# A change to a kernel

A Trainium2 kernel in raw Bass for eight cores. Each change is traced through the code before it is run; then its result is given, and at the end why.

## The reference

~~~python
import jax, jax.numpy as jnp
from jax import lax
import numpy as np
D_MODEL = 1024
BATCH = 16
SEQ = 2048
DEPTH = 2
D_MIX = D_MODEL
HEAD_DIM = 64
ATTN_WIDTH = D_MIX // 2
N_ATTN_HEADS = ATTN_WIDTH // HEAD_DIM
GCONV_WIDTH = D_MIX // 4
CCONV_WIDTH = D_MIX - ATTN_WIDTH - GCONV_WIDTH
DILATED_PAIRS = ((128, 1), (512, 4), (2048, 16))
ATTN_BLOCK = 128
GCONV_K = 3
CCONV_K = 31
D_FF = 11 * D_MODEL // 4
IN_SPLITS = (ATTN_WIDTH, ATTN_WIDTH, ATTN_WIDTH,
             GCONV_WIDTH, GCONV_WIDTH, GCONV_WIDTH,
             CCONV_WIDTH, CCONV_WIDTH)
D_IN = sum(IN_SPLITS)
RMS_EPS = 1e-6
LN_EPS = 1e-5
kernel_name = "hybrid_dilated_attn_gconv_conformer_macaron"
def rms_norm(x, g):
    xf = x.astype(jnp.float32)
    y = xf * lax.rsqrt(jnp.mean(xf * xf, axis=-1, keepdims=True) + RMS_EPS)
    return (y * g.astype(jnp.float32)).astype(x.dtype)
def layer_norm(x, g, b):
    xf = x.astype(jnp.float32)
    mu = jnp.mean(xf, axis=-1, keepdims=True)
    var = jnp.mean(jnp.square(xf - mu), axis=-1, keepdims=True)
    y = (xf - mu) * lax.rsqrt(var + LN_EPS)
    return (y * g.astype(jnp.float32) + b.astype(jnp.float32)).astype(x.dtype)
def swiglu(h, wg, wu, wd):
    return (jax.nn.silu(h @ wg) * (h @ wu)) @ wd
def causal_depthwise_conv(u, w):
    kw, c = w.shape
    return lax.conv_general_dilated(
        u, w[:, None, :], window_strides=(1,), padding=[(kw - 1, 0)],
        dimension_numbers=('NWC', 'WIO', 'NWC'), feature_group_count=c)
def alibi_slopes(n_heads):
    return jnp.exp2(-8.0 * jnp.arange(1, n_heads + 1, dtype=jnp.float32) / n_heads)
def dilated_branch(q, k, v, dil, n_steps, slopes):
    b, s, h, e = q.shape
    blk = ATTN_BLOCK
    L = s // dil
    nb = -(-L // blk)
    Lp = nb * blk
    def strided(t):
        return t.reshape(b, L, dil, h, e).transpose(0, 2, 3, 1, 4)
    qb = jnp.pad(strided(q), ((0, 0), (0, 0), (0, 0), (0, Lp - L), (0, 0)))
    qb = qb.reshape(b, dil, h, nb, blk, e)
    def band(t):
        tp = jnp.pad(t, ((0, 0), (0, 0), (0, 0), (blk, Lp - L), (0, 0)))
        prev = tp[:, :, :, :Lp].reshape(b, dil, h, nb, blk, e)
        cur = tp[:, :, :, blk:].reshape(b, dil, h, nb, blk, e)
        return jnp.concatenate([prev, cur], axis=4)
    kb = band(strided(k))
    vb = band(strided(v))
    scores = jnp.einsum('brhnqe,brhnke->brhnqk', qb, kb).astype(jnp.float32) * (e ** -0.5)
    qi = jnp.arange(blk)[:, None]
    kj = jnp.arange(2 * blk)[None, :]
    steps = qi - kj + blk
    key_pos = jnp.arange(nb)[:, None, None] * blk - blk + kj[None]
    valid = (steps >= 0) & (steps <= n_steps) & (key_pos >= 0)
    bias = -slopes[:, None, None, None] * (steps * dil).astype(jnp.float32)
    scores = jnp.where(valid, scores + bias, -jnp.inf)
    lse = jax.nn.logsumexp(scores, axis=-1)
    p = jnp.exp(scores - lse[..., None]).astype(v.dtype)
    o = jnp.einsum('brhnqk,brhnke->brhnqe', p, vb)
    o = o.reshape(b, dil, h, Lp, e)[:, :, :, :L].transpose(0, 3, 1, 2, 4).reshape(b, s, h, e)
    lse = lse.reshape(b, dil, h, Lp)[..., :L].transpose(0, 3, 1, 2).reshape(b, s, h)
    return o, lse
def dilated_attention(q, k, v):
    slopes = alibi_slopes(q.shape[2])
    outs, lses = [], []
    for window, dil in DILATED_PAIRS:
        o, l = dilated_branch(q, k, v, dil, window // dil, slopes)
        outs.append(o)
        lses.append(l)
    wts = jax.nn.softmax(jnp.stack(lses, axis=0), axis=0)
    return jnp.sum(wts[..., None].astype(q.dtype) * jnp.stack(outs, axis=0), axis=0)
def hybrid_mixer(h, w_in, w_out, gconv_w, cconv_w, cconv_b, cln_g, cln_b):
    b, s, _ = h.shape
    z = h @ w_in
    q, k, v, g_b, g_c, g_x, c_val, c_gate = jnp.split(
        z, list(np.cumsum(IN_SPLITS)[:-1]), axis=-1)
    def heads(t):
        return t.reshape(b, s, N_ATTN_HEADS, HEAD_DIM)
    y_attn = dilated_attention(heads(q), heads(k), heads(v)).reshape(b, s, ATTN_WIDTH)
    y_gconv = g_b * causal_depthwise_conv(g_c * g_x, gconv_w)
    u = c_val * jax.nn.sigmoid(c_gate)
    u = causal_depthwise_conv(u, cconv_w) + cconv_b
    y_cconv = jax.nn.silu(layer_norm(u, cln_g, cln_b))
    return jnp.concatenate([y_attn, y_gconv, y_cconv], axis=-1) @ w_out
def setup_inputs(seed: int = 0) -> dict:
    key = jax.random.key(seed)
    ks = jax.random.split(key, 20)
    f32 = jnp.float32
    def nrm(k, shape, fan_in):
        return jax.random.normal(k, shape, f32) * (fan_in ** -0.5)
    def gain(k, shape):
        return 1.0 + 0.01 * jax.random.normal(k, shape, f32)
    return {
        "x": jax.random.normal(ks[0], (BATCH, SEQ, D_MODEL), f32),
        "w_in": nrm(ks[1], (DEPTH, D_MODEL, D_IN), D_MODEL),
        "w_out": nrm(ks[2], (DEPTH, D_MIX, D_MODEL), D_MIX),
        "gconv_w": nrm(ks[3], (DEPTH, GCONV_K, GCONV_WIDTH), GCONV_K),
        "cconv_w": nrm(ks[4], (DEPTH, CCONV_K, CCONV_WIDTH), CCONV_K),
        "cconv_b": 0.01 * jax.random.normal(ks[5], (DEPTH, CCONV_WIDTH), f32),
        "cln_g": gain(ks[6], (DEPTH, CCONV_WIDTH)),
        "cln_b": 0.01 * jax.random.normal(ks[7], (DEPTH, CCONV_WIDTH), f32),
        "ffn1_wg": nrm(ks[8], (DEPTH, D_MODEL, D_FF), D_MODEL),
        "ffn1_wu": nrm(ks[9], (DEPTH, D_MODEL, D_FF), D_MODEL),
        "ffn1_wd": nrm(ks[10], (DEPTH, D_FF, D_MODEL), D_FF),
        "ffn2_wg": nrm(ks[11], (DEPTH, D_MODEL, D_FF), D_MODEL),
        "ffn2_wu": nrm(ks[12], (DEPTH, D_MODEL, D_FF), D_MODEL),
        "ffn2_wd": nrm(ks[13], (DEPTH, D_FF, D_MODEL), D_FF),
        "norm_ffn1": gain(ks[14], (DEPTH, D_MODEL)),
        "norm_mix": gain(ks[15], (DEPTH, D_MODEL)),
        "norm_ffn2": gain(ks[16], (DEPTH, D_MODEL)),
        "norm_final": gain(ks[17], (D_MODEL,)),
    }
def reference(x, w_in, w_out, gconv_w, cconv_w, cconv_b, cln_g, cln_b,
              ffn1_wg, ffn1_wu, ffn1_wd, ffn2_wg, ffn2_wu, ffn2_wd,
              norm_ffn1, norm_mix, norm_ffn2, norm_final):
    for l in range(DEPTH):
        x = x + 0.5 * swiglu(rms_norm(x, norm_ffn1[l]), ffn1_wg[l], ffn1_wu[l], ffn1_wd[l])
        x = x + hybrid_mixer(rms_norm(x, norm_mix[l]), w_in[l], w_out[l], gconv_w[l],
                             cconv_w[l], cconv_b[l], cln_g[l], cln_b[l])
        x = x + 0.5 * swiglu(rms_norm(x, norm_ffn2[l]), ffn2_wg[l], ffn2_wu[l], ffn2_wd[l])
    return rms_norm(x, norm_final)
~~~

## The kernel

This version passes the check below. Parts that the changes do not touch are left out, as marked.

~~~python
import contextlib
import numpy as np
import concourse.bass as bass
import concourse.mybir as mybir
from concourse.bass_utils import run_bass_kernel_spmd
F32 = mybir.dt.float32
BF16 = mybir.dt.bfloat16
ALU = mybir.AluOpType
AF = mybir.ActivationFunctionType
D = 1024
S = 2048
DFF = 2816
DIN = 2816
NCH = 8
NFC = 22
NT = 4
TS = 512
N_CORES = 8
SEQ_PER_CORE = 2
PL = 100
# ... lines 21 to 26 left out
class Prog:
# ... lines 28 to 33 left out
    def op(self, eng, fn, reads=(), writes=(), dma_key=None, nd=1):
        o = _Op()
        o.idx = len(self.ops)
        o.eng = eng
        o.fn = fn
# ... lines 39 to 75 left out
    def emit(self, nc, final_wait_ops=()):
# ... lines 77 to 87 left out
        with contextlib.ExitStack() as st:
            sems = {e: st.enter_context(nc.semaphore("s_" + e)) for e in COMPUTE}
            dsems = {k: st.enter_context(nc.semaphore("d_" + str(k))) for k in self.dma_counts}
# ... lines 91 to 94 left out
            def run_stream(ename, eobj):
                waited = {}
                for o in streams.get(ename, []):
                    need = {}
                    for d in o.deps:
                        do = ops[d]
                        if do.is_dma:
                            sem, val, k = dsems[do.key], 16 * do.count, ("d", do.key)
                        else:
                            if self._skip(do, ename):
                                continue
                            sem, val, k = sems[do.eng], do.sigidx, ("c", do.eng)
                        if need.get(k, (None, 0))[1] < val:
                            need[k] = (sem, val)
                    for k, (sem, val) in need.items():
                        if waited.get(k, 0) >= val:
                            continue
                        waited[k] = val
                        eobj.wait_ge(sem, val)
                    ins = o.fn(eobj)
# ... lines 115 to 117 left out
                    elif o.signal:
                        ins.then_inc(sems[o.eng], 1)
# ... lines 120 to 124 left out
            def _(e):
                run_stream("sp", e)
            @block.tensor
            def _(e):
                run_stream("pe", e)
            @block.scalar
            def _(e):
                run_stream("act", e)
            @block.vector
            def _(e):
                run_stream("dve", e)
            @block.gpsimd
            def _(e):
                run_stream("pool", e)
def build_program(nseq, layers):
# ... lines 140 to 155 left out
    K = 1024
    ABYTES = 172 * K
    H_o, R_o, Y_o, SB0 = 64 * K, 96 * K, 96 * K, 128 * K
    with contextlib.ExitStack() as st:
        sb = lambda n, s, d: st.enter_context(nc.sbuf_tensor(n, s, d))
        A = sb("A", [128, ABYTES // 2], BF16)
        WS = [sb("WS%d" % i, [128, 8, 128], F32) for i in range(NWS)]
        WB = [sb("WB%d" % i, [128, 8, 128], BF16) for i in range(NWB)]
        PAR = sb("PAR", [128, NPAR], F32)
        BIASB = sb("BIASB", [128, 12, 256], BF16)
        HALO = sb("HALO", [128, 4], BF16)
        IDF = sb("IDF", [128, 160], F32)
        IDB = sb("IDB", [128, 128], BF16)
        ONEB = sb("ONEB", [128, 128], BF16)
        ONEF = sb("ONEF", [128, 128], F32)
# ... lines 171 to 176 stand in the diff
        def rb(off, n):
            return A[:, off // 2: off // 2 + n]
        def rf(off, n):
            return A[:, off // 2: off // 2 + 2 * n].bitcast(F32)
        def ps(b):
            return ["P%d" % b]
        X = rf(0, NT * NCH * TS).rearrange("p (n c t) -> p n c t", n=NT, c=NCH)
        H = rb(H_o, NT * NCH * TS).rearrange("p (n c t) -> p n c t", n=NT, c=NCH)
        def xs(c, tt, n=1):
            return rg((tt * NCH + c) * 2 * K, 2 * K * n)
        def hs_(c, tt, n=1):
            return rg(H_o + (tt * NCH + c) * K, K * n)
        def tsl(tt):
            return slice(tt * TS, (tt + 1) * TS)
# ... lines 191 to 197 left out
        def emission(P, plan):
            cnt = {"sg": 0, "zb": 0, "e": 0, "pt": 0, "ev": 0, "fb": 0, "cb": 0}
            def nxt(k, n):
                v = cnt[k] % n
                cnt[k] += 1
                return v
            P.op("sp", lambda e: e.dma_start(out=PAR[:], in_=par_d), writes=["PAR"], dma_key="cPAR")
            P.op("sp", lambda e: e.dma_start(out=IDF[:], in_=ident_d), writes=["IDF"], dma_key="cIDF")
# ... lines 206 to 211 stand in the diff
                i = q
                P.op("sp", lambda e, q=q, i=i: e.dma_start(
                    out=WS[i][:].rearrange("p a b -> p (a b)"), in_=mask_d[:, q * 1024:(q + 1) * 1024]),
                    writes=["WS%d" % i], dma_key="WS%d" % i)
                P.op("pool", lambda e, q=q, i=i: e.tensor_copy(
                    out=BIASB[:, q * 4:(q + 1) * 4, :],
                    in_=WS[i][:].rearrange("p a b -> p (a b)").rearrange("p (t c) -> p t c", t=4)),
                    reads=["WS%d" % i], writes=["BIASB"])
            def wload(n):
                src, nk = plan[n]
# ... lines 222 to 236 left out
            bg = []
            def bg_step(n=1):
                for _ in range(n):
                    if bg:
                        bg.pop(0)()
            def bg_drain():
                bg_step(len(bg))
            def norm_tiles(gcol0, tiles, final=None, folds="dve"):
# ... lines 245 to 264 left out
                def scale(tt, c, si):
                    dst = H[:, tt, c, :] if final is None else X[:, tt, c, :]
# ... lines 267 to 280 left out
                nop = lambda: None
                return (a["q"] + a["f"] + b["q"][0:2] + a["t"] + [b["q"][2]] + a["r"] + [b["q"][3], a["s"][0], b["f"][0], a["s"][1], b["f"][1],
                        a["s"][2], b["f"][2], a["s"][3], b["f"][3]] + a["s"][4:] + [nop, nop] + b["t"] + [nop, nop] + b["r"] + b["s"])
            def ffn(l, which, gcol0, after, early):
                Wg, Wu, Wd = wg_d[which][l], wu_d[which][l], wd_d[which][l]
                for half in range(2):
# ... lines 287 to 289 left out
                    for fc in range(NFC):
                        jg = wtile(Wg[fc], 8)
# ... lines 292 to 316 left out
                    for dc in range(NCH):
                        js = [wtile(Wd[dc, :, 0:8, :], 8), wtile(Wd[dc, :, 8:16, :], 8), wtile(Wd[dc, :, 16:22, :], 6)]
                        for tl, tt in enumerate(tiles):
                            by = 4 + nxt("ev", 2)
                            for pc_ in range(3):
# ... lines 322 to 330 left out
                                    areads += rg(R_o + (fc * 1024 + tl * TS) * 2, TS * 2)
                                P.op("pe", mmd, reads=["WB%d" % js[pc_]] + areads, writes=ps(by))
                            P.op("dve", lambda e, by=by, dc=dc, tt=tt: e.scalar_tensor_tensor(
                                out=X[:, tt, dc, :], in0=PS[by], scalar=0.5, in1=X[:, tt, dc, :],
# ... lines 335 to 341 stand in the diff
                    for c in range(NCH):
                        i = e.matmul(PS[b], lhsT=WB[j][:, c, :], rhs=H[:, tt, c, :], start=(c == 0), stop=(c == NCH - 1))
                    return i
                P.op("pe", mm, reads=["WB%d" % j] + hs_(0, tt, NCH), writes=ps(b))
            def yoff(yc, tt):
                return Y_o + (yc * S + tt * TS) * 2
            CT_o = 96 * K
            GDG_o = 100 * K
            U_o = (101 * K, 105 * K)
            GT_o = (116 * K, 118 * K)
            GB_o = (109 * K, 170 * K)
            DGC_o = (144 * K, 146 * K)
            V_o = (128 * K, 136 * K)
            UR_o = (148 * K, 32 * K)
            URW = 2080
            V = [rf(o, S) for o in V_o]
            UR = [rb(o, 4 * URW).rearrange("p (g x) -> p g x", g=4) for o in UR_o]
            def gconv_setup(l, j, ct_o=CT_o, gdg_o=GDG_o, gx_o=GT_o, gb_o=GB_o):
                pc = l * PL + 24 + j * 3
                DG = rb(gdg_o, 3 * 128).rearrange("p (k m) -> p k m", k=3)
                P.op("pool", lambda e: e.memset(HALO[:, 2 * j:2 * j + 2], 0.0), writes=["HALO%d" % j])
                P.op("dve", lambda e: e.tensor_tensor(
                    out=DG, in0=IDF[:, 0:128].unsqueeze(1).to_broadcast([128, 3, 128]),
# ... lines 365 to 384 left out
                def conv(tt, b):
                    go = gb_o[tt % len(gb_o)]
                    to = ct_o + (tt % 2) * 2 * K
                    T = rb(to, TS + 2)
                    def cv(e):
                        for k in range(3):
                            i = e.matmul(PS[b], lhsT=DG[:, k, :], rhs=T[:, k:k + TS], start=(k == 0), stop=(k == 2))
                        return i
                    P.op("pe", cv, reads=rg(gdg_o, 768) + rg(to, 2 * TS + 4), writes=ps(b))
                    yo = yoff(4 + j, tt)
                    P.op("dve", lambda e: e.tensor_tensor(out=rb(yo, TS), in0=PS[b], in1=rf(go, TS), op=ALU.mult),
                         reads=ps(b) + rg(go, 2 * K), writes=rg(yo, TS * 2))
                return x, c, g, conv
            def cconv_setup(l, j):
                pc = l * PL + 30 + j * 32
                pb = l * PL + 94 + j
                DG = rb(DGC_o[j], 1024).rearrange("p (a m) -> p a m", m=32)
                P.op("dve", lambda e: e.tensor_tensor(
                    out=DG, in0=IDF[:, 128:160].unsqueeze(1).to_broadcast([128, 32, 32]),
                    in1=PAR[:, pc:pc + 32].unsqueeze(2).to_broadcast([128, 32, 32]), op=ALU.mult),
                    reads=["IDF", "PAR"], writes=rg(DGC_o[j], 2 * K))
                U = rb(U_o[j], S)
                def gate(tt, jw, b):
                    go = GT_o[tt % 2]
                    zproj(jw, tt, b)
                    P.op("act", lambda e: e.activation(out=rf(go, TS), in_=PS[b], func=AF.Tanh, scale=0.5),
                         reads=ps(b), writes=rg(go, 2 * K))
                def val(tt, jw, b):
                    go = GT_o[tt % 2]
                    zproj(jw, tt, b)
# ... lines 415 to 432 stand in the diff
                            for g in range(4):
                                i = e.matmul(PS[b][32 * g:32 * g + 32, :], lhsT=DG[:, g * 8 + q, :],
# ... lines 435 to 457 stand in the diff
                    P.op("pool", lambda e: e.tensor_tensor(out=RSC[:, tsl(tt)], in0=rf(so[0], TS), in1=rf(so[1], TS), op=ALU.add),
                         reads=rg(so[0], 2 * K) + rg(so[1], 2 * K), writes=rr)
                def stats(tt):
                    mr, rr = rg(MEAN_o + tt * 2 * K, 2 * K), rg(RSC_o + tt * 2 * K, 2 * K)
                    for b, src, sr in ((4, MEAN, mr), (5, RSC, rr)):
                        P.op("pe", lambda e, b=b, src=src: e.matmul(PS[b], lhsT=ONEF[:], rhs=src[:, tsl(tt)], start=True, stop=True),
# ... lines 464 to 470 stand in the diff
                         reads=mr, writes=rg(mo, 2 * K))
                    P.op("dve", lambda e: e.scalar_tensor_tensor(out=RSC[:, tsl(tt)], in0=PS[5], scalar=1.0 / 256, in1=rf(mo, TS),
                                                                 op0=ALU.mult, op1=ALU.subtract),
                         reads=ps(5) + rg(mo, 2 * K), writes=rr)
                def rs():
                    r = rg(RSC_o, 8 * K)
                    P.op("act", lambda e: e.activation(out=RSC, in_=RSC, func=AF.Ln, scale=1.0, bias=EPS[:, 1:2]), reads=r + ["EPS"], writes=r)
                    P.op("act", lambda e: e.activation(out=RSC, in_=RSC, func=AF.Exp, scale=-0.5), reads=r, writes=r)
                def apply(h, j):
                    t = slice(h * 1024, (h + 1) * 1024)
                    no = NRM_o[(2 * h + j) % 2]
                    NR = rf(no, 1024)
                    nr = rg(no, 4 * K)
                    P.op("dve", lambda e: e.tensor_tensor(out=NR, in0=V[j][:, t], in1=MEAN[:, t], op=ALU.subtract),
                         reads=rg(V_o[j] + h * 4 * K, 4 * K) + rg(MEAN_o + h * 4 * K, 4 * K), writes=nr)
                    P.op("dve", lambda e: e.tensor_tensor(out=NR, in0=NR, in1=RSC[:, t], op=ALU.mult),
                         reads=nr + rg(RSC_o + h * 4 * K, 4 * K), writes=nr)
                    yo = yoff(6 + j, 2 * h)
                    P.op("act", lambda e: e.activation(out=rb(yo, 1024), in_=NR, func=AF.Silu, bias=PAR[:, pbb + j:pbb + j + 1],
                                                       scale=PAR[:, pg + j:pg + j + 1]),
# ... lines 491 to 504 stand in the diff
                r, b = i // nb, i % nb
                if dil == 1:
                    return view[:, b * 128:(b + n) * 128]
                return view.rearrange("p (m r) -> p r m", r=dil)[:, r, b * 128:(b + n) * 128]
# ... lines 509 to 514 stand in the diff
                res = []
                state = {}
                def group(which, tt):
# ... lines 518 to 530 stand in the diff
                return res
# ... lines 532 to 538 stand in the diff
                def trs(e):
                    for k in range(8):
                        i = e.transpose(out=psb[:, k * 128:(k + 1) * 128], in_=tokset(VT, o, half * 8 + k), identity=IDB[:])
                    return i
                rd = rg(vo + half * 2 * K, 2 * K) if o == 0 else rg(vo, 4 * K)
                P.op("pe", trs, reads=rd + ["IDB"], writes=ps(b))
                P.op("act", lambda e: e.copy(out=VOB[slot].rearrange("p b (x f) -> p b x f", f=64)[:, :, 0:4:3, :],
                                             in_=psb.rearrange("p (b a f) -> p b a f", a=2, f=64)),
                     reads=ps(b), writes=rg(VO_o + 4 * K * slot, 4 * K))
            def attention(l, projs, fillers, late):
                units = []
                for t in range(4):
                    units.append((2, t, [(4 * t + j, 128) for j in range(4)], True))
                for r in range(4):
                    for p in range(2):
                        units.append((1, r, [(4 * r + 2 * p, 256), (4 * r + 2 * p + 1, 256 if p == 0 else 128)], p == 1))
# ... lines 555 to 601 stand in the diff
                    o, quad, blocks, last = units[u]
                    g0 = 6 * hp + 2 * (2 - o)
# ... lines 604 to 620 stand in the diff
                        for pi in sorted({st_[1] for st_ in steps}):
                            rd += rg(PT_o + 2 * K * pi, 2 * K)
                        for sl in sorted({(g0 + st_[0] // 8) % 4 for st_ in steps}):
                            rd += rg(VO_o + 4 * K * sl, 4 * K)
                        P.op("pe", f, reads=rd, writes=ps(4 + a))
                    if not last:
                        return
                    for a in range(2):
                        src = PS[4 + a]
                        sl = rg(ND_o[a], 8 * K)
                        if o == 2:
                            dst = ND[a].rearrange("p (m r) -> p r m", r=16)[:, 4 * quad:4 * quad + 4, :]
                            src = src.rearrange("p (r m) -> p r m", r=4)
                            P.op("dve", lambda e, dst=dst, src=src: e.tensor_copy(out=dst, in_=src), reads=ps(4 + a), writes=sl)
                            continue
                        if o == 1:
                            dst = ND[a].rearrange("p (m r) -> p r m", r=4)[:, quad, :]
                        else:
                            dst = ND[a][:, tsl(quad)]
# ... lines 640 to 644 left out
                def finish(hp, quad):
# ... lines 646 to 650 left out
                    def ln(a):
                        dst, src = (R_[0:64, :], ND[0][64:128, t]) if a == 0 else (R_[64:128, :], ND[1][0:64, t])
                        P.op("act", lambda e: e.activation(out=dst, in_=src, func=AF.Ln), reads=nr[a], writes=rr)
                    def ex():
                        P.op("act", lambda e: e.activation(out=R_, in_=R_, func=AF.Exp, scale=-1.0), reads=rr, writes=rr)
                    def mul():
                        for a in range(2):
                            rows = slice(64 * a, 64 * a + 64)
# ... lines 659 to 665 stand in the diff
                scores(1)
                for n in range(80):
                    hp, u = n // 20, n % 20
                    values(n)
                    while u == 19 and fin:
                        fin.pop(0)()
# ... lines 672 to 678 left out
                    if u in side and hp + side[u][0] < 4:
                        transposes(hp + side[u][0], side[u][1])
                    for fn in late.get(n, ()):
                        fn()
            def mixer(l, after):
                Win = w_in_d[l]
                for tt in (2, 3):
# ... lines 686 to 714 stand in the diff
                    cc[j][0](2, wts[j][0], zb())
                    if j == 0:
                        gconv(0, cb())
                    bg_step(2)
                    cc[j][1](2, wts[j][1], zb())
                    if j == 0:
# ... lines 721 to 761 stand in the diff
                    if k == 0 and tt > 0:
                        st1["f"][3](tt - 1, 6 + nxt("fb", 2))
# ... lines 764 to 773 stand in the diff
                        jw = wtile(Wout[dc], 8)
                        for tt in (2 * half, 2 * half + 1):
                            b = nxt("zb", 4)
                            def mm(e, jw=jw, b=b, tt=tt):
# ... lines 778 to 791 left out
                bg_drain()
# ... lines 793 to 800 left out
            def program():
                order = [(s, l, k) for s in range(nseq) for l in layers for k in range(3)]
                goff = (0, 8, 16)
                def tail(s, tiles, nexts):
                    steps = norm_tiles(2 * PL, tiles, final=lambda tt: store_x(s, tt))
# ... lines 806 to 815 left out
                for n, (s, l, k) in enumerate(order):
                    if n + 1 < len(order) and order[n + 1][0] == s:
                        _, l2, k2 = order[n + 1]
# ... lines 819 to 833 left out
        _, plan = emission(Prog(), [])
        P = Prog()
        finals, _ = emission(P, plan)
        P.emit(nc, final_wait_ops=finals)
# ... lines 838 to 863 left out
    for tid in range(12):
# ... lines 865 to 880 left out
    nb = x.shape[0]
# ... lines 882 to 892 left out
~~~

## The check

Each version is built for the chip and then run in the instruction-level simulator with its race detector on. The run must end, and the outputs must be finite and agree with the reference within bounds. A version can fail by a data race, a semaphore race, a deadlock, NaN or inf, wrong values, a read of memory that it has not written, or a refusal by the build. The simulator fills memory that was never written with NaN and refuses most reads of bytes that still belong to an earlier tile.

## Change 1, to the kernel above

~~~diff
--- before.py
+++ after.py
@@ -171,6 +171,7 @@
         EPS = sb("EPS", [128, 2], F32)
         PSUM = st.enter_context(nc.psum_tensor("psum", [128, 8, TS], F32))
         PS = [PSUM[:, i, :] for i in range(8)]
+        us_d = [nc.dram_tensor("ushift%d" % j, [128, 2080], BF16, kind="Internal").ap() for j in range(2)]
         xsp_d = nc.dram_tensor("xspill", [2, 128, NCH, TS], F32, kind="Internal").ap()
         def rg(off, nbytes):
             return ["R%d" % g for g in range(off // 1024, (off + nbytes - 1) // 1024 + 1)]
@@ -206,6 +207,10 @@
             P.op("pool", lambda e: e.tensor_copy(out=IDB[:], in_=IDF[:, 0:128]), reads=["IDF"], writes=["IDB"])
             P.op("pool", lambda e: e.memset(ONEB[:], 1.0), writes=["ONEB"])
             P.op("pool", lambda e: e.memset(ONEF[:], 1.0), writes=["ONEF"])
+            P.op("pool", lambda e: e.memset(rb(128 * K, 32), 0.0), writes=rg(128 * K, 64))
+            for j in range(2):
+                P.op("sp", lambda e, j=j: e.dma_start(out=us_d[j][:, 0:31], in_=rb(128 * K, 31)), reads=rg(128 * K, 62),
+                     writes=["US%d_0" % j], dma_key="US%d_0" % j)
             P.op("pool", lambda e: e.memset(EPS[:, 0:1], RMS_EPS), writes=["EPS"])
             P.op("pool", lambda e: e.memset(EPS[:, 1:2], LN_EPS), writes=["EPS"])
             for q in range(3):
@@ -335,7 +340,7 @@
                                 op0=ALU.mult, op1=ALU.add),
                                 reads=ps(by) + xs(dc, tt), writes=xs(dc, tt))
                             if dc > 0 or tl > 0:
-                                bg_step(2)
+                                bg_step(3)
                     bg_drain()
             def zproj(j, tt, b):
                 def mm(e):
@@ -415,18 +420,17 @@
                     P.op("dve", lambda e: e.scalar_tensor_tensor(out=U[:, tsl(tt)], in0=rf(go, TS), scalar=1.0, in1=PS[b],
                                                                  op0=ALU.add, op1=ALU.mult),
                          reads=ps(b) + rg(go, 2 * K), writes=rg(U_o[j] + tt * K, K))
-                def pads():
-                    P.op("pool", lambda e: e.memset(UR[j][:, :, 0:32], 0.0),
-                         writes=rg(UR_o[j], 8 * URW) + ["UR%d_%d" % (j, t) for t in range(NT)])
-                def shift(tt):
+                def shift(h):
+                    ur = ["UR%d_%d" % (j, h)]
+                    P.op("sp", lambda e: e.dma_start(out=us_d[j][:, 31 + h * 1024:31 + (h + 1) * 1024], in_=U[:, h * 1024:(h + 1) * 1024]),
+                         reads=rg(U_o[j] + 2 * h * K, 2 * K), writes=["US%d_%d" % (j, h)], dma_key="US%d_%d" % (j, h))
+                    lo, hi = (0, 1052) if h == 0 else (1052, 2076)
                     def f(e):
-                        r = []
-                        for d in range(4):
-                            for g in range(4):
-                                r.append(e.dma_start(out=UR[j][32 * d:32 * d + 32, g, 31 - d + tt * TS:31 - d + (tt + 1) * TS],
-                                                     in_=U[32 * g:32 * g + 32, tsl(tt)]))
-                        return r
-                    P.op("sp", f, reads=rg(U_o[j] + tt * K, K), writes=["UR%d_%d" % (j, tt)], dma_key="UR%d_%d" % (j, tt), nd=16)
+                        return [e.dma_start(out=UR[j][:, g, lo:hi],
+                                            in_=bass.AP(us_d[j].tensor, 32 * g * URW + lo, [[1, 4], [URW, 32], [1, hi - lo]]))
+                                for g in range(4)]
+                    P.op("sp", f, reads=["US%d_0" % j, "US%d_%d" % (j, h)], writes=ur + (rg(UR_o[j], 8 * URW) if h == 0 else []),
+                         dma_key="UR%d_%d" % (j, h), nd=4)
                 def conv(tt, b):
                     def cv(e):
                         for q in range(8):
@@ -435,23 +439,23 @@
                                              rhs=UR[j][:, g, tt * TS + 4 * q:tt * TS + 4 * q + TS],
                                              start=(q == 0), stop=(q == 7), skip_group_check=True)
                         return i
-                    P.op("pe", cv, reads=rg(DGC_o[j], 2 * K) + rg(UR_o[j], 8 * URW) + ["UR%d_%d" % (j, t) for t in range(tt + 1)],
+                    P.op("pe", cv, reads=rg(DGC_o[j], 2 * K) + rg(UR_o[j], 8 * URW) + ["UR%d_%d" % (j, t) for t in range(tt // 2 + 1)],
                          writes=ps(b))
                     P.op("act", lambda e: e.activation(out=V[j][:, tsl(tt)], in_=PS[b], func=AF.Identity,
                                                        bias=PAR[:, pb:pb + 1], scale=1.0),
                          reads=ps(b) + ["PAR"], writes=rg(V_o[j] + tt * 2 * K, 2 * K))
-                return gate, val, pads, shift, conv
+                return gate, val, shift, conv
             def cconv_ln(l):
                 pg = l * PL + 96
                 pbb = l * PL + 98
-                MEAN_o, RSC_o, SQV_o, NRM_o = 32 * K, 40 * K, 148 * K, (101 * K, 105 * K)
+                MEAN_o, RSC_o, SQV_o, NRM_o = 48 * K, 56 * K, 166 * K, (101 * K, 105 * K)
                 MEAN, RSC = rf(MEAN_o, S), rf(RSC_o, S)
                 def sums(tt):
                     vr = [rg(V_o[j] + tt * 2 * K, 2 * K) for j in range(2)]
                     mr, rr = rg(MEAN_o + tt * 2 * K, 2 * K), rg(RSC_o + tt * 2 * K, 2 * K)
                     P.op("pool", lambda e: e.tensor_tensor(out=MEAN[:, tsl(tt)], in0=V[0][:, tsl(tt)], in1=V[1][:, tsl(tt)], op=ALU.add),
                          reads=vr[0] + vr[1], writes=mr)
-                    so = [SQV_o + (2 * (tt % 2) + j) * 2 * K for j in range(2)]
+                    so = [SQV_o + j * 2 * K for j in range(2)]
                     for j in range(2):
                         P.op("act", lambda e, j=j: e.activation(out=rf(so[j], TS), in_=V[j][:, tsl(tt)], func=AF.Square),
                              reads=vr[j], writes=rg(so[j], 2 * K))
@@ -464,7 +468,7 @@
                              reads=sr + ["ONEF"], writes=ps(b))
                 def moments(tt):
                     mr, rr = rg(MEAN_o + tt * 2 * K, 2 * K), rg(RSC_o + tt * 2 * K, 2 * K)
-                    mo = SQV_o + (tt % 2) * 4 * K
+                    mo = NRM_o[0] + (tt % 2) * 2 * K
                     P.op("dve", lambda e: e.tensor_scalar(out=MEAN[:, tsl(tt)], in0=PS[4], scalar1=1.0 / 256, scalar2=None, op0=ALU.mult),
                          reads=ps(4), writes=mr)
                     P.op("act", lambda e: e.activation(out=rf(mo, TS), in_=MEAN[:, tsl(tt)], func=AF.Square),
@@ -491,14 +495,13 @@
                          reads=nr + ["PAR"], writes=rg(yo, 2 * K))
                 return sums, stats, moments, rs, apply
             DILS = (1, 4, 16)
-            QKV_o = (49 * K, 32 * K)
-            RC_o = 44 * K
+            QKV_o = (32 * K, 48 * K)
+            RC_o = 168 * K
             ND_o = (128 * K, 136 * K)
             VO_o, PT_o = 144 * K, 160 * K
             ND = [rf(o, S) for o in ND_o]
-            RC = rf(RC_o, 1024)
             VOB = [rb(VO_o + 4 * K * i, 2048).rearrange("p (b w) -> p b w", w=256) for i in range(4)]
-            PT = [rb(PT_o + 2 * K * i, 1024).rearrange("p (a w) -> p a w", a=2) for i in range(4)]
+            PT = [rb(PT_o + 2 * K * i, 1024).rearrange("p (k w) -> p k w", k=2) for i in range(4)]
             def tokset(view, o, i, n=1):
                 dil = DILS[o]
                 nb = 16 // dil
@@ -509,6 +512,10 @@
             def vones():
                 for i in range(4):
                     P.op("pool", lambda e, i=i: e.memset(VOB[i][:, :, 64:192], 1.0), writes=rg(VO_o + 4 * K * i, 4 * K))
+            def qzeros(i):
+                for a in range(2):
+                    P.op("pool", lambda e, a=a: e.memset(rb(QKV_o[i] + 4 * K * a, S)[64 - 64 * a:128 - 64 * a, :], 0.0),
+                         writes=rg(QKV_o[i] + 4 * K * a, 4 * K))
             def projections(l, hp):
                 Win = w_in_d[l]
                 base = QKV_o[hp % 2]
@@ -518,13 +525,19 @@
                     if tt == 0:
                         state["w"] = wtile(Win[4 * which + hp], 8)
                     b = 6 + nxt("fb", 2)
-                    off = base + which * 4 * K
-                    dst = rb(off, S)[:, tsl(tt)]
+                    off = base + (0, 8 * K, 12 * K)[which]
                     zproj(state["w"], tt, b)
-                    if tt % 2 == 0:
-                        P.op("act", lambda e: e.copy(out=dst, in_=PS[b]), reads=ps(b), writes=rg(off + tt * K, K))
-                    else:
-                        P.op("dve", lambda e: e.tensor_copy(out=dst, in_=PS[b]), reads=ps(b), writes=rg(off + tt * K, K))
+                    eng = "act" if tt % 2 == 0 else "dve"
+                    for a in range(2 if which == 0 else 1):
+                        if which == 0:
+                            rows = slice(64 * a, 64 * a + 64)
+                            dst, src, wr = rb(off + 4 * K * a, S)[rows, tsl(tt)], PS[b][rows, :], rg(off + 4 * K * a + tt * K, K)
+                        else:
+                            dst, src, wr = rb(off, S)[:, tsl(tt)], PS[b], rg(off + tt * K, K)
+                        if eng == "act":
+                            P.op("act", lambda e, dst=dst, src=src: e.copy(out=dst, in_=src), reads=ps(b), writes=wr)
+                        else:
+                            P.op("dve", lambda e, dst=dst, src=src: e.tensor_copy(out=dst, in_=src), reads=ps(b), writes=wr)
                 for which in (2, 1, 0):
                     for tt in range(NT):
                         res.append(lambda which=which, tt=tt: group(which, tt))
@@ -532,7 +545,7 @@
             def transposes(hp, g):
                 o, half = 2 - g // 2, g % 2
                 slot = (6 * hp + g) % 4
-                vo = QKV_o[hp % 2] + 8 * K
+                vo = QKV_o[hp % 2] + 12 * K
                 VT = rb(vo, S)
                 b = 6 + nxt("fb", 2)
                 psb = PS[b].bitcast(BF16)
@@ -555,47 +568,37 @@
                 for t in range(8):
                     units.append((0, t // 2, [(2 * t, 256), (2 * t + 1, 256 if t < 7 else 128)], t % 2 == 1))
                 fin = []
-                def krd(off, o, blocks):
+                def krd(off, o, blocks, m=1):
                     if o == 0:
                         lo, hi = blocks[0][0], min(16, blocks[-1][0] + 2)
-                        return rg(off + lo * 256, (hi - lo) * 256)
-                    return rg(off, 4 * K)
+                        return [x for a in range(m) for x in rg(off + a * 4 * K + lo * 256, (hi - lo) * 256)]
+                    return rg(off, 4 * K * m)
                 def scores(n):
                     hp, u = n // 20, n % 20
                     base = QKV_o[hp % 2]
-                    QT, KT = rb(base, S), rb(base + 4 * K, S)
+                    QZ, KT = rb(base, 2 * S).rearrange("p (a s) -> p a s", a=2), rb(base + 8 * K, S)
                     o, quad, blocks, _ = units[u]
                     sb_ = 2 * (n % 2)
                     pi = n % 4
-                    wid = sum(w for _, w in blocks)
+                    nb = 16 // DILS[o]
+                    tid = 2 * hp + 4 - 2 * o
                     def f(e):
-                        c0 = 0
+                        for k in range(2):
+                            if o == 2:
+                                bias = BIASB[:, tid:tid + 2, 0:128].unsqueeze(2).to_broadcast([128, 2, 2, 128])
+                            else:
+                                bias = BIASB[:, tid:tid + 2, :]
+                            e.matmul(PS[sb_ + k], lhsT=IDB[:], rhs=bias, start=True, stop=False, skip_group_check=True)
                         for m, (i, w) in enumerate(blocks):
-                            for a in range(2):
-                                rows = slice(a * 64, (a + 1) * 64)
-                                e.matmul(PS[sb_ + a][:, c0:c0 + w], lhsT=tokset(KT[rows, :], o, i),
-                                         rhs=tokset(QT[rows, :], o, i, w // 128), start=(m == 0), stop=False,
-                                         skip_group_check=True)
-                            c0 += w
-                        for a in range(2):
-                            tid = 2 * hp + a + 4 - 2 * o
-                            if o == 2:
-                                ins = e.matmul(PS[sb_ + a], lhsT=IDB[:],
-                                               rhs=BIASB[:, tid, 0:128].unsqueeze(1).to_broadcast([128, 4, 128]),
-                                               start=False, stop=True, skip_group_check=True)
-                            elif wid == 512:
-                                ins = e.matmul(PS[sb_ + a], lhsT=IDB[:],
-                                               rhs=BIASB[:, tid, :].unsqueeze(1).to_broadcast([128, 2, 256]),
-                                               start=False, stop=True, skip_group_check=True)
-                            else:
-                                for (c0, w) in ((0, 256), (256, 128)):
-                                    ins = e.matmul(PS[sb_ + a][:, c0:c0 + w], lhsT=IDB[:], rhs=BIASB[:, tid, 0:w],
-                                                   start=False, stop=True, skip_group_check=True)
+                            k, c0 = (m // 2, 128 * (m % 2)) if o == 2 else (m, 0)
+                            r, b = i // nb, i % nb
+                            q = QZ if o == 0 else QZ.rearrange("p a (m r) -> p a r m", r=DILS[o])[:, :, r, :]
+                            ins = e.matmul(PS[sb_ + k].rearrange("p (a q) -> p a q", a=2)[:, :, c0:c0 + w], lhsT=tokset(KT, o, i),
+                                           rhs=q[:, :, b * 128:b * 128 + w], start=False, stop=True, skip_group_check=True)
                         return ins
-                    P.op("pe", f, reads=krd(base, o, blocks) + krd(base + 4 * K, o, blocks) + ["IDB", "BIASB"],
+                    P.op("pe", f, reads=krd(base, o, blocks, 2) + krd(base + 8 * K, o, blocks) + ["IDB", "BIASB"],
                          writes=ps(sb_) + ps(sb_ + 1))
-                    P.op("act", lambda e: e.activation(out=PT[pi][:, :, 0:wid], in_=PSUM[:, sb_:sb_ + 2, 0:wid],
-                                                       func=AF.Exp, scale=0.125),
+                    P.op("act", lambda e: e.activation(out=PT[pi], in_=PSUM[:, sb_:sb_ + 2, :], func=AF.Exp, scale=0.125),
                          reads=ps(sb_) + ps(sb_ + 1), writes=rg(PT_o + 2 * K * pi, 2 * K))
                 def values(n):
                     hp, u = n // 20, n % 20
@@ -604,17 +607,16 @@
                     for a in range(2):
                         steps = []
                         if o == 0 and quad > 0 and blocks[0][0] % 4 == 0:
-                            steps.append((blocks[0][0] - 1, (n - 1) % 4, 384, 128, 0))
-                        c0 = 0
-                        for (i, w) in blocks:
+                            steps.append((blocks[0][0] - 1, (n - 1) % 4, 1, 128, 128, 0))
+                        for m, (i, w) in enumerate(blocks):
+                            k, c0 = (m // 2, 128 * (m % 2)) if o == 2 else (m, 0)
                             wv = w if not (o == 0 and i % 4 == 3) else 128
-                            steps.append((i, n % 4, c0, wv, (i % 4) * 128))
-                            c0 += w
+                            steps.append((i, n % 4, k, c0, wv, (i % 4) * 128))
                         first = blocks[0][0] % 4 == 0
                         def f(e, a=a, steps=steps, first=first):
-                            for m, (i, pi, c0, w, d0) in enumerate(steps):
+                            for m, (i, pi, k, c0, w, d0) in enumerate(steps):
                                 ins = e.matmul(PS[4 + a][:, d0:d0 + w], lhsT=VOB[(g0 + i // 8) % 4][:, i % 8, a * 128:(a + 1) * 128],
-                                               rhs=PT[pi][:, a, c0:c0 + w], start=(first and m == 0), stop=(m == len(steps) - 1),
+                                               rhs=PT[pi][:, k, a * 256 + c0:a * 256 + c0 + w], start=(first and m == 0), stop=(m == len(steps) - 1),
                                                skip_group_check=True)
                             return ins
                         rd = []
@@ -659,7 +661,7 @@
                             P.op("dve", lambda e, rows=rows, a=a: e.tensor_tensor(out=Yv[rows, :], in0=ND[a][rows, t], in1=R_[rows, :],
                                                                                   op=ALU.mult),
                                  reads=nr[a] + rr, writes=yw)
-                    return [lambda: (ln(0), ln(1)), lambda: (ex(), mul())]
+                    return [lambda: (ln(0), ln(1), ex()), mul]
                 nfill = {19: 2, 0: 1, 1: 1, 2: 1, 3: 1, 5: 1, 7: 1, 9: 1, 11: 1, 13: 1, 15: 1}
                 side = {1: (0, 2), 4: (0, 3), 8: (0, 4), 10: (0, 5), 12: (1, 0), 14: (1, 1)}
                 scores(0)
@@ -686,29 +688,28 @@
                     P.op("sp", lambda e, tt=tt: e.dma_start(out=xsp_d[tt - 2], in_=X[:, tt, :, :]),
                          reads=xs(0, tt, NCH), writes=["DX%d" % tt], dma_key="XS%d" % tt)
                 def reload(tt):
-                    P.op("sp", lambda e: e.dma_start(out=X[:, tt, :, :], in_=xsp_d[tt - 2]),
+                    P.op("act", lambda e: e.dma_start(out=X[:, tt, :, :], in_=xsp_d[tt - 2]),
                          reads=["DX%d" % tt], writes=xs(0, tt, NCH), dma_key="XR%d" % tt)
-                bg.extend(norm_tiles(l * PL + 8, [2, 3], folds="pool"))
+                bg.extend(norm_tiles(l * PL + 8, [2, 3], folds="dve"))
                 cc = [cconv_setup(l, j) for j in range(2)]
                 gx, gc, gb, gconv = gconv_setup(l, 0)
                 zb = lambda: nxt("zb", 4)
                 cb = lambda: 4 + nxt("cb", 2)
-                def pair(j, tts, extra=()):
-                    gate, val, pads, shift, conv = cc[j]
+                def pair(j):
+                    gate, val, shift, conv = cc[j]
                     jg, jv = wtile(Win[20 + j], 8), wtile(Win[18 + j], 8)
-                    for tt in tts:
-                        gate(tt, jg, zb())
-                        bg_step(2)
-                    for tt in tts:
-                        val(tt, jv, zb())
-                        bg_step(2)
-                pair(0, (0, 1))
-                pair(1, (0, 1))
+                    for fn, jw in ((gate, jg), (val, jv)):
+                        for tt in (0, 1):
+                            fn(tt, jw, zb())
+                            bg_step(2)
+                pair(0)
+                pair(1)
                 jx, jc, jb = wtile(Win[16], 8), wtile(Win[14], 8), wtile(Win[12], 8)
                 for fn, jw in ((gx, jx), (gc, jc), (gb, jb)):
                     for tt in (0, 1):
                         fn(tt, jw, zb())
                         bg_step(2)
+                cc[0][2](0)
                 wts = []
                 for j in range(2):
                     wts.append((wtile(Win[20 + j], 8), wtile(Win[18 + j], 8)))
@@ -721,41 +722,36 @@
                         gconv(1, cb())
                     bg_step(2)
                 bg_drain()
+                cc[1][2](0)
                 for j in range(2):
-                    cc[j][2]()
-                    for tt in range(3):
-                        cc[j][3](tt)
-                for j in range(2):
+                    cc[j][3](0, cb())
                     cc[j][0](3, wts[j][0], zb())
                     cc[j][1](3, wts[j][1], zb())
-                    cc[j][3](3)
+                    cc[j][2](1)
                 jx, jc, jb = wtile(Win[16], 8), wtile(Win[14], 8), wtile(Win[12], 8)
-                order = [(gx, jx, 2), (gx, jx, 3), (gc, jc, 2), (gc, jc, 3), (gb, jb, 2), (gb, jb, 3)]
-                convs = [(0, 0), (0, 1), (0, 2), (1, 0), (1, 1), (0, 3), (1, 2), (1, 3)]
-                for n, (j, tt) in enumerate(convs):
-                    cc[j][4](tt, cb())
-                    if n in (0, 1, 2, 3, 4, 6):
-                        fn, jw, t2 = order.pop(0)
-                        fn(t2, jw, zb())
-                gconv(2, zb())
-                gconv(3, zb())
                 sums, stats, moments, rs, apply = cconv_ln(l)
-                nop = lambda: None
-                bg.extend([lambda: sums(0), lambda: sums(1), nop, lambda: stats(0), lambda: (moments(0), sums(2)), lambda: stats(1),
-                           lambda: (moments(1), sums(3)), nop, lambda: stats(2), lambda: moments(2), lambda: stats(3), lambda: moments(3),
-                           rs] + [lambda h=h, j=j: apply(h, j) for h in range(2) for j in range(2)] + [vones])
+                conv = lambda j, tt: (lambda: cc[j][3](tt, cb()))
+                for fn in [conv(0, 1), lambda: gx(2, jx, zb()), conv(1, 1), lambda: sums(0), lambda: gx(3, jx, zb()),
+                           lambda: gc(2, jc, zb()), lambda: gc(3, jc, zb()), conv(0, 2), lambda: gb(2, jb, zb()), conv(1, 2),
+                           lambda: sums(1), lambda: gb(3, jb, zb()), conv(0, 3), lambda: gconv(2, zb()), conv(1, 3), lambda: sums(2),
+                           lambda: gconv(3, zb())]:
+                    fn()
+                qzeros(0)
                 projs = [projections(l, hp) for hp in range(4)]
-                for fn in projs[0]:
+                steps = [lambda: stats(0), lambda: (moments(0), sums(3)), lambda: stats(1), lambda: moments(1), lambda: stats(2),
+                         lambda: moments(2), lambda: stats(3), lambda: (moments(3), rs()), None, lambda: apply(0, 0), lambda: apply(0, 1),
+                         lambda: apply(1, 0)]
+                for fn, step in zip(projs[0], steps):
                     fn()
-                    bg_step(2)
-                bg_drain()
-                transposes(0, 0)
-                transposes(0, 1)
+                    if step is not None:
+                        step()
+                apply(1, 1)
+                qzeros(1)
                 fillers = projs[1] + projs[2] + projs[3]
                 st1 = {}
                 def g1(k, tt):
                     if k == 0 and tt == 0:
-                        st1["f"] = gconv_setup(l, 1, 49 * K, 61 * K, (53 * K, 55 * K), (57 * K, 59 * K))
+                        st1["f"] = gconv_setup(l, 1, 32 * K, 44 * K, (36 * K, 38 * K), (40 * K, 42 * K))
                     if tt == 0:
                         st1[k] = wtile(Win[(17, 15, 13)[k]], 8)
                     st1["f"][k](tt, st1[k], 6 + nxt("fb", 2))
@@ -764,10 +760,13 @@
                 for tt in range(NT):
                     for k in range(3):
                         fillers.append(lambda k=k, tt=tt: g1(k, tt))
+                vones()
+                transposes(0, 0)
+                transposes(0, 1)
                 for _ in range(2):
                     fillers.pop(0)()
-                attention(l, projs, fillers, {76: [lambda: st1["f"][3](3, 6 + nxt("fb", 2))], 77: [lambda: reload(3)]})
-                reload(2)
+                attention(l, projs, fillers, {76: [lambda: st1["f"][3](3, 6 + nxt("fb", 2))], 78: [lambda: reload(2)]})
+                reload(3)
                 Wout = w_out_d[l]
                 for half in range(2):
                     for dc in range(NCH):
~~~

### Trace

1. Hunks in order.
- New DRAM `us_d[j]` [128,2080] bf16.
- Pool memset of 64 bytes at 128K, and two DMAs zeroing columns 0..30 of `us_d`.
- `bg_step(3)` in the ffn.
- `pads` goes. `shift(h)` writes U to DRAM and reads four shifted copies into `UR[j]` in two halves, keys `US%d_%d` and `UR%d_%d`.
- `conv` waits on `t in range(tt // 2 + 1)`.
- `MEAN_o, RSC_o, SQV_o` move to 48K, 56K, 166K; square scratch is single; `moments` scratch moves to 101K.
- `QKV_o` = (32K, 48K), `RC_o` = 168K, `PT` layout [k, w], `qzeros`, zero-padded Q.
- `projections` splits Q by head; V moves to +12K.
- `scores` puts bias first over banks sb_, sb_+1; `values` indexes `PT[pi][:, k, a*256+c0..]`.
- `finish` is regrouped. `reload` goes to the act queue. The mixer is reordered: convs and sums interleave. gconv 1 buffers move to 32K..45K.

2. DRAM contents. U goes to columns 31..2078. Half 0 dumps columns 31..1054 and half 1 dumps 1055..2078. The half 0 read covers lo=0..1051 plus d up to 3, so column 1054 at most. The half 1 read covers 1052..2075 plus 3, so 2078, and it names both `US%d_0` and `US%d_%d`. Column 2079 is never read. UR[32d+c, g, x] = us[32g+c, x+d] = U[32g+c, x+d-31], which matches the old placement at 31-d. No unwritten byte is read.

3. Conv ranges. conv(1) reads x up to 512+28+511 = 1051, inside half 0. conv(2) starts at 1024 and ends at 1563, waiting on both halves. conv(3) ends at 2075, and half 1 stops at 2075. The list `range(tt // 2 + 1)` gives UR_0 for tt 0,1 and both for 2,3. Closed.

4. Reuse of `us_d` by a later layer. The half 0 dump writes `US_0`, which both earlier UR reads name, so it waits on them; the half 1 dump writes `US_1`, read only by the half 1 fetch, and touches no column of half 0's fetch. The initial zeroing DMA shares the key, but the dump waits on it as earlier writer. Closed. The source has shape [4,32,n] against [128,n]; element counts agree, 128n each. Whether the builder objects to the shape is not visible in the printed lines.

5. Where does UR[1] end? `URW = 2080`, four groups, 2 bytes: 16640 bytes, from 32768 to 49408. `MEAN_o` is now 48K = 49152. So 256 bytes overlap. The overlapped elements start at flat element (49152-32768)/2 = 8192. Group 3 starts at 6240, so x = 1952..2079 of g = 3. MEAN there is tile 0, its first 64 fp32 values.

6. Are those UR bytes live when MEAN tile 0 is written? The new order runs `conv(0, 1), gx(2), conv(1, 1), lambda: sums(0), ..., conv(1, 2), ..., conv(1, 3)`. `sums(0)` writes `MEAN[:, tsl(0)]` on pool, bytes 49152..51199. conv(1,3) comes later and reads g = 3 from x = 1536 through 2075, including 1952..2075. So live bytes are overwritten.

7. Does anything order the pool write against the DMA that fills them? The half 1 fetch for j=1 fills x 1052..2075 in every g, bytes 49152..49399 included. It was issued in the preceding loop by `cc[j][2](1)`. Its writes list is `ur + (rg(...) if h == 0 else [])`, so for h = 1 only the name `UR1_1`, with no R48. `sums(0)` names `rg(MEAN_o, 2K)` = R48, R49 plus V tiles 0. Through R48 it finds the half 0 fetch and the readers conv(1,0), conv(1,1). Those convs name `UR1_0` only. V tile 0 comes from conv(0,0) and conv(1,0), again half 0. The first PE wait on `UR1_1` is in conv(1,2), emitted after `sums(0)`.

8. Could the sp queue order them indirectly? Weight loads for `jx` and others may be waited on after the fetch was issued. The Trainium skill's DMA page says completion is not FIFO per issuing engine and only the full completion count shows that data landed. No wait of pool, or of what pool waits on, names `UR1_1` itself. Thus a DMA write and a pool write hit bytes 49152..49399 with no direct wait between them.

9. If the DMA lands first, conv(1,3) reads fp32 sums as bf16 for channels of group 3, giving wrong values at late positions. If pool lands first, MEAN tile 0 columns 0..61 are spoiled before `stats(0)`. Either order is wrong.

10. UR[0] at 148K..164.25K against `SQV_o` 166K..170K: disjoint. GB at 170K: disjoint. `moments` scratch at 101K..105K is U[0], already dumped, and named through rg. Half 0 of UR[0] is filled before `bg_drain`; the norm scratch addresses are in omitted lines, so this remains open.

11. Attention. qzeros a=0 clears rows 64:128, a=1 rows 0:64, complementary to the Q copies. qzeros(0) follows conv(1,3), and qzeros(1) follows apply(1,1), past the last MEAN/RSC use. The zero halves survive hp 0 to 2 and 1 to 3. Scores: the bias matmul with start=True covers all 512 columns of each bank, then QK adds to half ranges. For o=2, m=3 gives k=1, c0=128; values reads the same. The carried step for o=0 uses k=1, c0=128, the second half of the 256-wide block. Closed.

12. `reload(2)` at n=78 writes 32K..48K, after the gconv of tile 3 at 76. hp 3 uses 48K..64K, and `reload(3)` follows attention. The act-written buffers there were later read by dve or pe, which the reload waits on through rg, so an act-queue skip would do no harm. Closed.

13. Weighing. The overlap of UR[1] with MEAN tile 0 is certain in address, and the missing name R48 on the half 1 fetch leaves two writes without a direct wait between them. It is met at `sums(0)` in the first mixer, before any output comparison. Wrong values would be the consequence if the race went unreported. The forecast is a data race between the half 1 UR fetch and the pool sum.

Verdict before the run: it fails with a data race (chance of passing: 4 in 100).

### Result

The version produced NaN or inf.

~~~text
NonfiniteError: A has 24 nan elements, 0.03662109375%
~~~

## Trying a fix

Steps 5, 6 and 9 found it: 65,536 elements of `A` fit the [128, 512] operand of `conv(1, 3)`, and the 24 NaN fit fp32 sums read there as bf16. The repair must put `sums(0)` after `conv(1, 3)`; the other tiles do not overlap `UR[1]`.

~~~diff
--- before.py
+++ after.py
@@ -732,7 +732,7 @@
                 sums, stats, moments, rs, apply = cconv_ln(l)
                 conv = lambda j, tt: (lambda: cc[j][3](tt, cb()))
-                for fn in [conv(0, 1), lambda: gx(2, jx, zb()), conv(1, 1), lambda: sums(0), lambda: gx(3, jx, zb()),
+                for fn in [conv(0, 1), lambda: gx(2, jx, zb()), conv(1, 1), lambda: gx(3, jx, zb()),
                            lambda: gc(2, jc, zb()), lambda: gc(3, jc, zb()), conv(0, 2), lambda: gb(2, jb, zb()), conv(1, 2),
-                           lambda: sums(1), lambda: gb(3, jb, zb()), conv(0, 3), lambda: gconv(2, zb()), conv(1, 3), lambda: sums(2),
+                           lambda: sums(1), lambda: gb(3, jb, zb()), conv(0, 3), lambda: gconv(2, zb()), conv(1, 3), lambda: sums(0), lambda: sums(2),
                            lambda: gconv(3, zb())]:
                     fn()
~~~

`conv(1, 3)` waits for `UR1_1` and reads R48, so the moved pool write of R48 follows both the fetch and its last reader. `sums(1)` starts at 50K, clear of `UR[1]`, and `stats(0)` still comes after `sums(0)`. No space or semaphore is added. The left-out norm scratch, which might meet `UR[0]` before `bg_drain()`, and the new attention code, not yet shown to run correctly, are the remaining risks. Chance of passing: 82 in 100.

The patched version failed with a data race.

~~~text
RaceCondition: Serialization hazard (Pool instruction with Q7 core 4 writing SBUF partitions 64-79 then Pool instruction with Q7 core 0 writing SBUF partitions 64-79): the earlier instruction is Pool instruction #181 and engine Pool is only synchronized with Pool instructions through #179 when the current instruction issues; two Q7 cores both reading, or both writing, the same 16 SBUF partitions at the same time can corrupt data and hang the Pool engine (seen on trn2 hardware). Make the Pool engine wait for the earlier instruction's completion before it issues the current one.
Earlier instruction:
I-46031 :  PL TensorTensor out=[dt.float32@A_set+15360:[[44032, 128], [1, 512]]] in=[dt.float32@A_set+42496:[[44032, 128], [1, 512]], dt.float32@A_set+43008:[[44032, 128], [1, 512]]] op=AluOpType.add  update:S[s_pool]++1
Current instruction:
[cut]
~~~

### A second try, on top of the first

The NaN are no longer reported; a second fault that they hid now shows. The earlier Pool instruction #181 writes fp32 element 15360, byte 60K: the `RSC` add of `sums(2)`, started at partition 0, where core 4 serves partitions 64-79. The current instruction is cut; from the order of emission it is the first memset of `qzeros(0)`. Its operand `[64 - 64 * a:128 - 64 * a, :]` starts at partition 64 for `a = 0`, so core 0 serves 64-79. It shares no address with the add, and Pool is synchronized only through #179. Later full-width Pool work, such as `sums(3)` or `vones`, meets the same change of core. A repair has to keep partitions on their own cores: one full-width memset over both Q copies does so in `qzeros(0)` and `qzeros(1)`.

~~~diff
--- before.py
+++ after.py
@@ -514,7 +514,5 @@
                     P.op("pool", lambda e, i=i: e.memset(VOB[i][:, :, 64:192], 1.0), writes=rg(VO_o + 4 * K * i, 4 * K))
             def qzeros(i):
-                for a in range(2):
-                    P.op("pool", lambda e, a=a: e.memset(rb(QKV_o[i] + 4 * K * a, S)[64 - 64 * a:128 - 64 * a, :], 0.0),
-                         writes=rg(QKV_o[i] + 4 * K * a, 4 * K))
+                P.op("pool", lambda e: e.memset(rb(QKV_o[i], 2 * S), 0.0), writes=rg(QKV_o[i], 8 * K))
             def projections(l, hp):
                 Win = w_in_d[l]
~~~

The memset now starts at partition 0, so each core keeps its 16 partitions across neighbouring Pool instructions. It also clears the rows that hold Q, but the Q copies are emitted later and name the same R granules, so they wait and overwrite. The region is 8K as before, and `qzeros(1)` still follows the last `MEAN` and `RSC` reads. The remaining risk is attention code that no run has yet shown correct. Chance of passing: 86 in 100.

The patched version passed the check.

The run confirms both patches together. The new call order was also run without the memset: the NaN report was gone and the Pool hazard appeared. The memset was not tested alone, and the patched version was not run on a chip. They cure both faults, giving up the early `sums(0)` and clearing Q rows that are overwritten anyway. "must put" is too strong: moving `MEAN_o` would do. So is "has to keep": a Pool wait would do. Naming the R granules in the h = 1 fetch would supply a direct wait, but alone it would leave `sums(0)` ahead of `conv(1, 3)`.

## Why change 1 failed

The rule for the first fault is in the code: bytes with a reader still to come must not be reused, and a shared name such as R48 orders accesses as they are emitted, so it makes the overwrite wait for earlier readers only. Before the change `MEAN_o` was 32K, inside `UR[1]`, but every `sums` came after all the convs.

The second fault has another rule. The Q7 cores are counted from the start partition of a Pool operand, so neighbouring Pool instructions with different starts can put two cores on the same 16 partitions, and Pool's program order does not keep those cores apart. Before the change no printed Pool operand started off partition 0.

On a chip the early pool sum spoils what `conv(1, 3)` has still to read (not run).

The trace in hindsight. Steps 5 and 6 found the overlap and the live read. Step 9 foresaw the bf16 read but said only "giving wrong values". The low half of an fp32 sum is nearly random, and about one in 256 has the all-ones exponent; x = 1952..2047 holds 48 low halves on 128 partitions, 6144 in all, which predicts about 24 non-finite elements.

Step 13 ranked a race with the half 1 fetch first and made the bad read its consequence. The overwrite needs no race: even with the fetch landed in time, the emission order puts `sums(0)` before `conv(1, 3)`. No run reported a race between the half 1 fetch and the pool sum. In the patched version `sums(0)` waits through R48 for `conv(1, 3)`, which has waited for `UR1_1`, so that pair is ordered.

Step 11 closed `qzeros` after asking which rows it clears and what it follows. It never asked at which partition each Pool memset starts, which was the second fault.

To carry over. When a change moves a scratch buffer and interleaves its writer with readers of a neighbour, compute the neighbour's padded end in bytes and check for a later reader. If fp32 data can be read as bf16, expect NaN from the low halves. For each new Pool instruction, compare its start partition with that of the Pool instructions around it, even where no address is shared.
